# A change to a kernel

A Trainium2 kernel in raw Bass for eight cores. Each change is traced through the code before it is run; then its result is given, and at the end why.

## The inputs

From the reference program:

~~~python
D_MODEL = 2048
BATCH = 1
SEQ = 8192
DEPTH = 1
CHUNK = 64
SGU_BLOCK = 128
D_A = 2048
G_A = 8
DG_A = D_A // G_A
D_B = 2048
CONV_W = 31
D_FF = 5632
PLE_DIM = 256
IN_COLS = 2 * D_A + 2 * D_B + 2 * D_MODEL
EPS = 1e-6
def setup_inputs(seed: int = 0) -> dict:
    key = jax.random.key(seed)
    ks = iter(jax.random.split(key, 40))
    L = DEPTH
    def w(shape, fan_in):
        return jax.random.normal(next(ks), shape, jnp.float32) * fan_in ** -0.5
    def gain(shape):
        return 1.0 + 0.05 * jax.random.normal(next(ks), shape, jnp.float32)
    def bias(shape):
        return 0.02 * jax.random.normal(next(ks), shape, jnp.float32)
    return {
        "x": jax.random.normal(next(ks), (BATCH, SEQ, D_MODEL), jnp.float32),
        "p": jax.random.normal(next(ks), (DEPTH, BATCH, SEQ, PLE_DIM), jnp.float32),
        "ffn1_norm": gain((L, D_MODEL)),
        "ffn1_w_gate": w((L, D_MODEL, D_FF), D_MODEL),
        "ffn1_w_up": w((L, D_MODEL, D_FF), D_MODEL),
        "ffn1_w_down": w((L, D_FF, D_MODEL), D_FF),
        "mix_norm": gain((L, D_MODEL)),
        "w_in": w((L, D_MODEL, IN_COLS), D_MODEL),
        "sgu_ln_g": gain((L, D_A)),
        "sgu_ln_b": bias((L, D_A)),
        "sgu_w": w((L, G_A, SGU_BLOCK, SGU_BLOCK), SGU_BLOCK) * 0.5,
        "sgu_b": 1.0 + 0.05 * jax.random.normal(next(ks), (L, G_A, SGU_BLOCK), jnp.float32),
        "w_a_proj": w((L, D_A, D_MODEL), D_A),
        "dw_w": w((L, CONV_W, D_B), CONV_W),
        "dw_b": bias((L, D_B)),
        "conv_ln_g": gain((L, D_B)),
        "conv_ln_b": bias((L, D_B)),
        "w_b_proj": w((L, D_B, D_MODEL), D_B),
        "w_out": w((L, D_MODEL, D_MODEL), D_MODEL),
        "ffn2_norm": gain((L, D_MODEL)),
        "ffn2_w_gate": w((L, D_MODEL, D_FF), D_MODEL),
        "ffn2_w_up": w((L, D_MODEL, D_FF), D_MODEL),
        "ffn2_w_down": w((L, D_FF, D_MODEL), D_FF),
        "ple_norm": gain((L, D_MODEL)),
        "w_ple_gate": w((L, D_MODEL, D_MODEL), D_MODEL),
        "w_ple_proj": w((L, PLE_DIM, D_MODEL), PLE_DIM),
        "final_norm": gain((D_MODEL,)),
    }
~~~

## The kernel

This version passes the check below. Parts that the changes do not touch are left out, as marked.

~~~python
import numpy as np
from contextlib import ExitStack
import concourse.bass as bass
import concourse.mybir as mybir
from concourse.bass_utils import run_bass_kernel_spmd
F32 = mybir.dt.float32
BF16 = mybir.dt.bfloat16
ALU = mybir.AluOpType
AF = mybir.ActivationFunctionType
D = 2048
FF = 5632
T = 1024
TN = 512
HN = 32
NDC = 16
NFC = 44
NCORES = 8
EPS = 1e-6
CW = 31
NS = 6
V_F1, V_MIX, V_SG, V_SB, V_DWB, V_CG, V_CB, V_F2, V_PLE, V_FIN = range(10)
# ... lines 22 to 28 stand in the diff
        self.count = {}
        self.freed = {}
    def start(self):
        self.count = {}
    def ev(self, sem, event, frees=()):
        n = self.count.get(sem, 0) + 1
        self.count[sem] = n
        self.value[sem, event] = n
        for buf in frees:
            self.freed[buf] = (sem, n)
        return 1
    def at(self, sem, event):
        return self.value.get((sem, event), 1)
class Slots:
    def __init__(self, name, n, marks):
        self.name, self.n, self.marks = name, n, marks
        self.where = {}
        self.holder_before = {}
        self.start()
    def start(self):
        self.k = 0
        self.holder = [None] * self.n
    def take(self, use):
        i = self.k % self.n
        self.k += 1
        before = self.holder[i]
        self.holder[i] = use
        self.where[use] = i
        self.holder_before[use] = before
        return i, None if before is None else self.marks.freed.get((self.name, before), (None, 1))
class Walked:
    def then_inc(self, sem, n):
        return self
    def wait_ge(self, sem, n):
        return self
# ... lines 64 to 67 left out
def glu_units(i, halo):
    js = list(range(SLICES[i][0] // 2, SLICES[i][1] // 2))
# ... lines 70 to 92 left out
                yield x, q
def ple_units():
    for lo, hi in ((0, 8), (8, 16)):
        for x in (A, B):
            for dc in range(lo, hi):
# ... lines 98 to 114 stand in the diff
            for c in DVE_CONV[i:i + 2]:
                yield c, k
XN_A = {2: (0, 3), 3: (3, 6), 4: (6, 9), 5: (9, 12), 6: (12, 14), 7: (14, 16)}
def build_nc():
    nc = bass.Bass("TRN2", target_bir_lowering=False, dynamic_dma_scratch_size=8192)
    def din(name, shape):
        return nc.dram_tensor(name, shape, F32, kind="ExternalInput").ap()
    xT = din("xT", [D, T])
    xh = din("xh", [D, HN])
    pT = din("pT", [256, T])
    vecs_d = din("vecs", [128, NV * NDC])
    dww_d = din("dww", [128, NDC * CW])
# ... lines 127 to 130 left out
    for nm, nt, nk in (("f1g", 22, 16), ("f1u", 22, 16), ("f1d", 16, 16), ("f1e", 8, 12), ("win", 48, 16),
                       ("wa", 8, 16), ("wb", 8, 16), ("wo", 8, 16),
                       ("f2g", 22, 16), ("f2u", 22, 16), ("f2d", 16, 16), ("f2e", 8, 12),
                       ("wpg", 8, 16)):
        wd[nm] = din(nm, [nt, 128, nk * 256])
    wpp_d = din("wpp", [128, 2 * D])
    oT = nc.dram_tensor("oT", [D, T], F32, kind="ExternalOutput").ap()
    hsp = nc.dram_tensor("hsp", [128, 2 * NDC * TN], F32, kind="Internal").ap()
    hspv = hsp.rearrange("p (x k n) -> p x k n", x=2, n=TN)
# ... lines 140 to 144 left out
    def sb(name, shape, dt):
        return st.enter_context(nc.sbuf_tensor(name, shape, dt))
    def sem(name):
        return st.enter_context(nc.semaphore(name))
    h = sb("h", [128, 2, NDC, TN], F32)
    xn = sb("xn", [128, 2, NDC, TN], BF16)
    ring = sb("ring", [128, NS, 4096], BF16)
    G = sb("G", [128, 16896], BF16)
    hh = sb("hh", [128, NDC, HN], F32)
    ztail = sb("ztail", [128, NDC, HN], BF16)
    tmp = sb("tmp", [128, 4, TN], F32)
    tmd = sb("tmd", [128, TN], F32)
# ... lines 157 to 162 stand in the diff
    ones1 = sb("ones1", [128, 128], BF16)
    onesD = sb("onesD", [128, 128], BF16)
    onesF = sb("onesF", [128, 128], F32)
    vecs = sb("vecs_sb", [128, NV, NDC], F32)
    dww = sb("dww_sb", [128, NDC, CW], F32)
    wmT = sb("wmT", [128, 8, 128], BF16)
    Cc = sb("Cc", [128, NDC, 128], F32)
    hmask = sb("hmask_sb", [128, 1], F32)
    vstats = sb("vstats", [128, 4, 4, 6], F32)
    vmv = sb("vmv", [128, 4, 2], F32)
    vrs = sb("vrs", [128, 4], F32)
    vnm = sb("vnm", [128, 4], F32)
    ps = st.enter_context(nc.psum_tensor("ps", [128, 8, 512], F32))
    gbuf = G[:, 0:16384].rearrange("p (k x n) -> p k x n", x=2, n=TN)
    gh = G[:, 16384:16896].rearrange("p (k n) -> p k n", n=HN)
    bsB = G[:, 14336:16384].bitcast(F32).rearrange("p (g i) -> p g i", i=128)
    R1 = h[:, A, :, :]
# ... lines 180 to 192 stand in the diff
    def mv(p, dm):
        return m2[p][:, dm % 8, 0 if dm >= 8 else 1, :]
    pTb = Cc[:, 0:8, :].rearrange("p a b -> p (a b)").bitcast(BF16).rearrange("p (k n) -> p k n", k=2)
    wpp = G[:, 12288:16384].rearrange("p (k n) -> p k n", k=2)
    outs = G[:, 0:8192].bitcast(F32).rearrange("p (s n) -> p s n", n=TN)
    marks = Marks()
    ev, at = marks.ev, marks.at
    banks = Slots("bank", 6, marks)
# ... lines 201 to 210 stand in the diff
    wm_ld = sem("wm_ld")
    p_ld = sem("p_ld")
    x_ld = [[sem("x_ld%d%d" % (x, i)) for i in range(4)] for x in range(2)]
    w_ld = [sem("w_ld%d" % i) for i in range(NS)]
    h_sp = [[sem("h_sp%d%d" % (x, i)) for i in range(4)] for x in range(2)]
# ... lines 216 to 218 left out
    ident_ok = sem("ident_ok")
    wm_masked = sem("wm_masked")
    cc_ok = sem("cc_ok")
    mm_ok = sem("mm_ok")
# ... lines 223 to 237 left out
    vnm_ok = sem("vnm_ok")
    vhat_ok = sem("vhat_ok")
    s_ok = sem("s_ok")
    ya_ok = sem("ya_ok")
    zh_ok = sem("zh_ok")
# ... lines 243 to 248 stand in the diff
    var_ok = sem("var_ok")
    yc_ok = sem("yc_ok")
    yn_ok = sem("yn_ok")
    yb_ok = sem("yb_ok")
# ... lines 253 to 255 left out
    def weight_order():
        def ffn(s):
            for i, (f0, f1) in enumerate(SLICES):
# ... lines 259 to 264 left out
        for p in range(2):
# ... lines 266 to 279 left out
            for n in range(1, 8):
                yield "win", 40 + GB_ORDER[n]
                yield "wb", GB_ORDER[n - 1]
            yield "wb", GB_ORDER[7]
# ... lines 284 to 288 left out
    order = list(weight_order())
# ... lines 290 to 293 left out
    def pe_prog(e):
        tile = [0]
        have = {}
        def bank(use):
            b, freed = banks.take(use)
            if freed:
                e.wait_ge(freed[0], freed[1])
            return b
# ... lines 302 to 308 left out
        def mms(out, lhs, rhs, nk, first=True, ready=None):
            for k in range(nk):
                if ready is not None:
                    e.wait_ge(xn_ok, at(xn_ok, (ready[0], ready[1], k)))
                ins = e.matmul(out, lhs(k), rhs(k), start=(first and k == 0), stop=(k == nk - 1),
                               skip_group_check=True)
            return ins
        def stat(s, x):
            e.wait_ge(sum_ok, at(sum_ok, (s, x, NDC - 1)))
            e.matmul(ps[:, 6 + x, :], onesF[:, :], rs[:, x, :], start=True, stop=True,
                     skip_group_check=True).then_inc(mm_ok, ev(mm_ok, (s, "stat", x)))
        def stat_h(s):
            b = bank((s, "stath"))
            e.wait_ge(sq_ok, at(sq_ok, (s, H)))
            i = sqs.where.get((s, H), 0)
            for dc in range(NDC):
                ins = e.matmul(ps[:, b, 0:HN], onesD[:, :], sq[:, i, dc * HN:(dc + 1) * HN], start=(dc == 0),
                               stop=(dc == NDC - 1), skip_group_check=True)
            ins.then_inc(mm_ok, ev(mm_ok, (s, "stath"), [("sq", (s, H))]))
        def ffn(s, nxt):
            halo = s == "f1"
            for i, (f0, f1) in enumerate(SLICES):
                for n, (x, j) in enumerate(glu_units(i, halo)):
                    tg, wg = weight((s, "g", j))
                    tu, wu = weight((s, "u", j))
                    if x == H:
                        if i == 0 and j == 0:
                            e.wait_ge(xnh_ok, at(xnh_ok, s))
                        b = bank((s, "h", j))
                        for c, (wt, fl) in enumerate(((wg, 0), (wg, 1), (wu, 0), (wu, 1))):
                            ins = mms(ps[:, b, c * HN:(c + 1) * HN], lambda k: wt[:, k, fl * 128:(fl + 1) * 128],
                                      lambda k: xnh[:, k, :], NDC, c == 0)
                        ins.then_inc(mm_ok, ev(mm_ok, (s, "h", j), [("w", tg), ("w", tu)]))
# ... lines 342 to 344 left out
                    for fl in range(2):
                        f = 2 * j + fl
                        for kind, t, wt in (("gate", tg, wg), ("up", tu, wu)):
                            use = (s, kind, x, f)
                            b = bank(use)
                            mms(ps[:, b, :], lambda k: wt[:, k, fl * 128:(fl + 1) * 128], lambda k: xn[:, x, k, :],
                                NDC, True, (s, x) if f == 0 and kind == "gate" else None).then_inc(
                                mm_ok, ev(mm_ok, use, [("w", t)]))
                            if i == 0 and x == A and kind == "gate" and f == (3 if s == "f1" else 0):
                                stat(s, B)
                for x, q in down_units(i, halo):
                    t, wt = weight((s, "d", i, q))
                    nk = f1 - f0
                    if x == H:
                        if q == 0:
                            e.wait_ge(g_ok, at(g_ok, (s, H, f1 // 2 - 1)))
                        b = bank((s, "dh", i, q))
                        for l in range(2):
                            ins = mms(ps[:, b, l * HN:(l + 1) * HN], lambda k: wt[:, k, l * 128:(l + 1) * 128],
                                      lambda k: gh[:, k, :], nk, l == 0)
                        ins.then_inc(mm_ok, ev(mm_ok, (s, "dh", i, q), [("w", t)]))
# ... lines 366 to 368 left out
                    for l in range(2):
                        dc = 2 * q + l
                        use = (s, "down", i, x, dc)
                        b = bank(use)
# ... lines 373 to 378 left out
        def mask_sums():
            e.wait_ge(wm_masked, 1)
            for half in range(2):
                b = bank(("cc", half))
                for gl in range(4):
# ... lines 384 to 400 stand in the diff
            e.matmul(ps[:, 6, :], onesF[:, :], rs[:, 1, :], start=True, stop=True,
                     skip_group_check=True).then_inc(mm_ok, ev(mm_ok, (p, "csum")))
            e.wait_ge(sum_ok, at(sum_ok, (p, "ysq", last)))
            e.matmul(ps[:, 7, :], onesF[:, :], rs[:, 0, :], start=True, stop=True,
                     skip_group_check=True).then_inc(mm_ok, ev(mm_ok, (p, "csq")))
        def gate_mms(p, side, j):
            t, wt = weight((p, "mixg", side, j))
            for l in range(2):
                use = (p, "mixg", side, 2 * j + l)
                b = bank(use)
                mms(ps[:, b, :], lambda k: wt[:, k, l * 128:(l + 1) * 128], lambda k: xn[:, p, k, :],
                    NDC).then_inc(mm_ok, ev(mm_ok, use, [("w", t)]))
        def proj_mms(p, side, j, src):
            t, wt = weight((p, "mixp", side, j))
            for l in range(2):
                use = (p, "mixp", side, 2 * j + l)
                b = bank(use)
                mms(ps[:, b, :], lambda k: wt[:, k, l * 128:(l + 1) * 128], lambda k: src[:, k, :],
                    NDC).then_inc(mm_ok, ev(mm_ok, use, [("w", t)]))
        def glu(p, c):
# ... lines 421 to 423 left out
            for nm, t, wt in (("glu_b", tb_, wtb), ("glu_a", ta, wta)):
                b = bank((p, nm, c))
                mms(ps[:, b, :], lambda k: wt[:, k, l * 128:(l + 1) * 128], lambda k: xn[:, p, k, :],
                    NDC, True, ("mix", p) if p == 0 and c == 0 and nm == "glu_b" else None).then_inc(
                    mm_ok, ev(mm_ok, (p, nm, c), [("w", t)]))
                if p == 0 and c == 0 and nm == "glu_b":
                    stat("mix", B)
            if p == 0:
                if c == 0:
                    e.wait_ge(xnh_ok, at(xnh_ok, "mix"))
                b = bank((p, "glu_h", c))
                for n, wt in enumerate((wtb, wta)):
# ... lines 436 to 443 stand in the diff
            t1, _ = weight((p, "v", 2 * cb + 1))
            s0 = t0 % NS
            wt = ring[:, s0:s0 + 2, :].rearrange("p s (k n) -> p s k n", n=256)
            use = (p, "v", tb, cb)
            b = bank(use)
# ... lines 449 to 452 left out
        def u(p, c):
            l = c % 2
            t, wt = weight((p, "u", c // 2))
            b = bank((p, "s", c))
            for tb in range(4):
                if c == 0:
                    e.wait_ge(vhat_ok, at(vhat_ok, (p, tb)))
                ins = e.matmul(ps[:, b, tb * 128:(tb + 1) * 128], vhat[p][:, tb, c * 128:(c + 1) * 128],
                               wmT[:, c // 2, :], start=(tb == 0), stop=True, skip_group_check=True)
            ins.then_inc(mm_ok, ev(mm_ok, (p, "s", c)))
            b = bank((p, "u", c))
            mms(ps[:, b, :], lambda k: wt[:, k, l * 128:(l + 1) * 128], lambda k: xn[:, p, k, :],
                NDC).then_inc(mm_ok, ev(mm_ok, (p, "u", c), [("w", t)]))
        def mix(p):
            for kind, n in STEPS:
                if kind == "glu":
                    glu(p, n)
                if kind == "v":
                    v(p, n)
                if kind == "u":
                    u(p, n)
                if kind == "ga":
                    gate_mms(p, 0, n)
                    if n == 0:
                        e.wait_ge(ya_ok, at(ya_ok, (p, NDC - 1)))
# ... lines 478 to 483 stand in the diff
                if n == 1:
                    e.wait_ge(yb_ok, at(yb_ok, (p, NDC - 1)))
                proj_mms(p, 1, GB_ORDER[n - 1], yb[p])
            proj_mms(p, 1, GB_ORDER[7], yb[p])
        def wo():
            for x, q in wo_units():
# ... lines 490 to 492 left out
                for l in range(2):
                    dc = 2 * q + l
                    use = ("wo", x, dc)
                    b = bank(use)
# ... lines 497 to 500 left out
        def ple():
            for n, (x, dc) in enumerate(ple_units()):
# ... lines 503 to 505 left out
                b = bank(use)
# ... lines 507 to 511 left out
                use = ("pp", x, dc)
                b = bank(use)
                mms(ps[:, b, :], lambda k: wpp[:, k, dc * 128:(dc + 1) * 128],
                    lambda k: pTb[:, k, x * TN:(x + 1) * TN], 2).then_inc(mm_ok, ev(mm_ok, use))
# ... lines 516 to 519 left out
        for dc in range(NDC):
            e.wait_ge(sq_ok, at(sq_ok, ("f1", A, dc)))
            ins = e.matmul(ps[:, 6, :], onesD[:, :], sq[:, sqs.where.get(("f1", A, dc), 0), :], start=(dc == 0),
                           stop=(dc == NDC - 1), skip_group_check=True)
            ins.then_inc(mm_ok, ev(mm_ok, ("f1", "stat", A) if dc == NDC - 1 else ("f1", "statA", dc),
# ... lines 525 to 532 left out
    def act_prog(e):
        def tmp_take(use):
            i, freed = tmps.take(use)
            if freed:
                e.wait_ge(freed[0], freed[1])
            return i
        def sq_take(use):
            i, freed = sqs.take(use)
            if freed:
                e.wait_ge(freed[0], freed[1])
# ... lines 543 to 549 left out
        def square_h(s):
            i = sq_take((s, H))
            e.activation(sq[:, i, :].rearrange("p (k n) -> p k n", n=HN), hh[:, :, :], AF.Square).then_inc(
# ... lines 553 to 556 left out
        def std_h(s):
            e.wait_ge(mm_ok, at(mm_ok, (s, "stath")))
            e.activation(rstdh[:, :], ps[:, banks.where.get((s, "stath"), 0), 0:HN], AF.Sqrt, bias=EPS).then_inc(
                std_ok, ev(std_ok, (s, H), [("bank", (s, "stath"))]))
        def silu(s, x, f):
# ... lines 562 to 564 left out
            e.activation(tmp[:, i, :], ps[:, banks.where[use], :], AF.Silu).then_inc(
                gate_ok, ev(gate_ok, use, [("bank", use)]))
        def ffn(s, nxt):
            halo = s == "f1"
            for i in range(3):
                for n, (x, j) in enumerate(glu_units(i, halo)):
                    if x == H:
                        use = (s, "h", j)
                        k, freed = tmphs.take(use)
                        if freed:
                            e.wait_ge(freed[0], freed[1])
                        e.wait_ge(mm_ok, at(mm_ok, use))
                        e.activation(tmph[:, k, :], ps[:, banks.where[use], 0:2 * HN], AF.Silu).then_inc(
# ... lines 578 to 588 left out
            for x, q in down_units(2, halo):
# ... lines 590 to 594 left out
                    for dc in (2 * q, 2 * q + 1):
                        e.wait_ge(h_ok, at(h_ok, (s, 2, x, dc)))
                        square(nxt, x, dc)
                if q == 7 and x == (H if halo else A):
                    std(nxt, A)
# ... lines 600 to 612 stand in the diff
                e.activation(rs[:, 0, :], R1[:, c, :], AF.Square).then_inc(sq_ok, ev(sq_ok, (p, "ysq", c)))
                return
            i = sq_take((p, "ysq", c))
            e.activation(sq[:, i, :], R1[:, c, :], AF.Square).then_inc(sq_ok, ev(sq_ok, (p, "ysq", c)))
        def glu(p, c):
            use = (p, "glu_b", c)
            i = tmp_take(use)
# ... lines 620 to 629 stand in the diff
                i, freed = tmphs.take(use)
                if freed:
                    e.wait_ge(freed[0], freed[1])
                e.wait_ge(mm_ok, at(mm_ok, use))
                e.activation(tmph[:, i, 0:HN], ps[:, banks.where[use], 0:HN], AF.Sigmoid).then_inc(
                    gate_ok, ev(gate_ok, use))
# ... lines 636 to 647 stand in the diff
            if i == 0 and p == 0:
                e.wait_ge(xn_ok, at(xn_ok, ("mix", B, NDC - 1)))
            if i == 0 and p == 1:
                e.wait_ge(m_ok, at(m_ok, (0, 2, 7)))
            if cb == 0 and p == 0:
                e.wait_ge(h_sp[B][tb], 16)
            e.wait_ge(mm_ok, at(mm_ok, use))
            e.activation(vtm[:, tb, cb * 512:(cb + 1) * 512], ps[:, banks.where[use], :], AF.Copy).then_inc(
                v_ok, ev(v_ok, use, [("bank", use)]))
        def v_norm(p, tb):
            if tb == 0:
                e.wait_ge(vnm_ok, at(vnm_ok, p))
            e.activation(vhat[p][:, tb, :], vtm[:, tb, :], AF.Identity, bias=vnm[:, tb:tb + 1],
                         scale=vrs[:, tb:tb + 1]).then_inc(vhat_ok, ev(vhat_ok, (p, tb)))
        def gate_sigmoid(p, side, dm):
# ... lines 663 to 665 left out
            e.activation(tmp[:, i, :], ps[:, banks.where[use], :], AF.Sigmoid).then_inc(
                gate_ok, ev(gate_ok, use, [("bank", use)]))
        def mix(p):
            for g, (kind, n) in enumerate(STEPS):
                if kind == "glu":
# ... lines 671 to 673 left out
                    glu(p, n)
                    if n >= 12:
                        v_norm(p, n - 12)
                if kind == "v":
                    v(p, n)
                if kind == "ga":
                    if n == 0:
                        e.wait_ge(ya_ok, at(ya_ok, (p, NDC - 1)))
                    if n == 6:
# ... lines 683 to 685 left out
                        e.activation(rs[:, 0, :], tmd[:, :], AF.Sqrt, bias=EPS).then_inc(
                            std_ok, ev(std_ok, (p, "conv")))
# ... lines 688 to 692 left out
            for c in range(NDC):
                e.wait_ge(yn_ok, at(yn_ok, (p, c)))
                e.activation(yb[p][:, c, :], R1[:, c, :], AF.Silu, bias=vecs[:, V_CB, c:c + 1],
                             scale=vecs[:, V_CG, c:c + 1]).then_inc(yb_ok, ev(yb_ok, (p, c)))
# ... lines 697 to 707 left out
        def ple():
            units = list(ple_units())
            for n, (x, dc) in enumerate(units):
# ... lines 711 to 713 left out
                e.activation(tmp[:, i, :], ps[:, banks.where[use], :], AF.Sigmoid).then_inc(
# ... lines 715 to 738 left out
    def dve_prog(e):
# ... lines 740 to 742 left out
        def xns(s, vi, x, lo, hi):
            e.wait_ge(rstd_ok, at(rstd_ok, (s, x)))
            for dc in range(lo, hi):
                e.scalar_tensor_tensor(xn[:, x, dc, :], h[:, x, dc, :], vecs[:, vi, dc:dc + 1], rs[:, x, :],
                                       ALU.mult, ALU.mult).then_inc(xn_ok, ev(xn_ok, (s, x, dc)))
        def xn_h(s, vi):
# ... lines 749 to 751 left out
            for dc in range(NDC):
                ins = e.scalar_tensor_tensor(xnh[:, dc, :], hh[:, dc, :], vecs[:, vi, dc:dc + 1], rstdh[:, :],
                                             ALU.mult, ALU.mult)
            ins.then_inc(xnh_ok, ev(xnh_ok, s))
        def product(s, x, f):
# ... lines 757 to 759 left out
            e.tensor_tensor(gbuf[:, f % 16, x, :], tmp[:, tmps.where[gate], :], ps[:, banks.where[up], :],
                            ALU.mult).then_inc(g_ok, ev(g_ok, (s, x, f), [("bank", up), ("tmp", gate)]))
        def ffn(s, vi, nxt, vn):
            halo = s == "f1"
            for i in range(3):
                for n, (x, j) in enumerate(glu_units(i, halo)):
                    if x == H:
# ... lines 767 to 769 left out
                        e.tensor_tensor(gh[:, f:f + 2, :],
                                        tmph[:, tmphs.where[use], :].rearrange("p (k n) -> p k n", n=HN),
                                        ps[:, banks.where[use], 2 * HN:4 * HN].rearrange("p (k n) -> p k n", n=HN),
                                        ALU.mult).then_inc(
                            g_ok, ev(g_ok, (s, H, j), [("bank", use), ("tmph", use)]))
# ... lines 775 to 794 left out
                for x, q in down_units(i, halo):
                    if x == H:
                        use = (s, "dh", i, q)
                        e.wait_ge(mm_ok, at(mm_ok, use))
                        e.scalar_tensor_tensor(hh[:, 2 * q:2 * q + 2, :],
                                               ps[:, banks.where[use], 0:2 * HN].rearrange("p (k n) -> p k n", n=HN),
                                               0.5, hh[:, 2 * q:2 * q + 2, :], ALU.mult, ALU.add).then_inc(
                            hh_ok, ev(hh_ok, (s, i, q), [("bank", use)]))
                        continue
                    for dc in (2 * q, 2 * q + 1):
                        use = (s, "down", i, x, dc)
                        e.wait_ge(mm_ok, at(mm_ok, use))
                        e.scalar_tensor_tensor(h[:, x, dc, :], ps[:, banks.where[use], :], 0.5, h[:, x, dc, :],
                                               ALU.mult, ALU.add).then_inc(
                            h_ok, ev(h_ok, (s, i, x, dc), [("bank", use)]))
                        if i == 2 and x == B and dc >= 6:
# ... lines 811 to 818 stand in the diff
                for gl in range(4):
                    g = half * 4 + gl
                    for c in (2 * g, 2 * g + 1):
                        e.scalar_tensor_tensor(Cc[:, c, :], ps[:, banks.where[use], gl * 128:(gl + 1) * 128],
                                               vecs[:, V_SB, c:c + 1], bsB[:, g, :], ALU.mult, ALU.add).then_inc(
                            cc_ok, ev(cc_ok, c, [("bank", use)]))
            e.wait_ge(cc_ok, at(cc_ok, NDC - 1))
        def norm_a(s, vi, n):
            if n == 1:
                recip(s, A)
            if n in XN_A:
                xns(s, vi, A, XN_A[n][0], XN_A[n][1])
# ... lines 831 to 844 stand in the diff
                z = z_view(p, c)
                if k == 0:
                    if p == 0:
                        e.wait_ge(h_sp[A][c // 4], 16)
                    e.wait_ge(z_ok, at(z_ok, (p, c)))
                    e.tensor_scalar(R1[:, c, :], z[:, 2:2 + TN], dww[:, c, 0:1], vecs[:, V_DWB, c:c + 1], ALU.mult,
                                    ALU.add).then_inc(tap_ok, ev(tap_ok, (p, c, 0)))
                    continue
                e.wait_ge(tap_ok, at(tap_ok, (p, c, k - 1)))
                ins = e.scalar_tensor_tensor(R1[:, c, :], z[:, 2 + k:2 + k + TN], dww[:, c, k:k + 1], R1[:, c, :],
                                             ALU.mult, ALU.add)
                if k < CW - 1:
                    ins.then_inc(tap_ok, ev(tap_ok, (p, c, k)))
                else:
                    ins.then_inc(y_ok, ev(y_ok, (p, c)))
# ... lines 860 to 869 stand in the diff
                e.scalar_tensor_tensor(z[:, 0:HN], ps[:, banks.where[use], HN:2 * HN], hmask[:, 0:1],
                                       tmph[:, tmphs.where[use], 0:HN], ALU.mult, ALU.mult).then_inc(
                    z_ok, ev(z_ok, (p, c, "halo"), [("bank", use), ("tmph", use)]))
            else:
# ... lines 874 to 877 left out
            e.tensor_tensor(z[:, HN:HN + TN], ps[:, banks.where[a], :], tmp[:, tmps.where[b], :],
                            ALU.mult).then_inc(z_ok, ev(z_ok, (p, c), [("bank", a), ("tmp", b)]))
# ... lines 880 to 884 left out
        def v_norm(p):
# ... lines 886 to 892 left out
            e.scalar_tensor_tensor(vnm[:, :], vmv[:, :, 0], -1.0, vrs[:, :], ALU.mult, ALU.mult).then_inc(
                vnm_ok, ev(vnm_ok, p))
        def u(p, c):
# ... lines 896 to 900 left out
            e.scalar_tensor_tensor(tmp[:, i, :].rearrange("p (t i) -> p t i", i=128),
                                   ps[:, banks.where[use], :].rearrange("p (t i) -> p t i", i=128),
                                   vecs[:, V_SG, c:c + 1], Cc[:, c:c + 1, :].to_broadcast([128, 4, 128]),
                                   ALU.mult, ALU.add).then_inc(s_ok, ev(s_ok, (p, c), [("bank", use)]))
        def u_out(p, c):
# ... lines 906 to 908 left out
            e.tensor_tensor(ya[:, c, :], tmp[:, c % 4, :], ps[:, banks.where[use], :], ALU.mult).then_inc(
                ya_ok, ev(ya_ok, (p, c), [("bank", use)]))
        def m_a(p, dm):
# ... lines 912 to 914 left out
            e.tensor_tensor(ma(p, dm), tmp[:, tmps.where[gate], :], ps[:, banks.where[use], :], ALU.mult).then_inc(
                m_ok, ev(m_ok, (p, 0, dm), [("bank", use), ("tmp", gate)]))
        def m_b(p, dm):
            gate, use = (p, "mixg", 1, dm), (p, "mixp", 1, dm)
            i = tmps.where[gate]
            e.wait_ge(gate_ok, at(gate_ok, gate))
            e.wait_ge(mm_ok, at(mm_ok, use))
            e.tensor_tensor(tmp[:, i, :], tmp[:, i, :], ps[:, banks.where[use], :], ALU.mult).then_inc(
                m_ok, ev(m_ok, (p, 1, dm), [("bank", use)]))
            e.wait_ge(m_ok, at(m_ok, (p, 1, dm)))
            e.tensor_tensor(mv(p, dm), tmp[:, i, :], ma(p, dm), ALU.add).then_inc(
                m_ok, ev(m_ok, (p, 2, dm), [("tmp", gate)]))
        def y_variance(p):
            e.wait_ge(mu_ok, at(mu_ok, p))
            e.tensor_tensor(tmd[:, :], rs[:, 1, :], rs[:, 1, :], ALU.mult).then_inc(var_ok, ev(var_ok, (p, "musq")))
# ... lines 930 to 932 left out
            e.wait_ge(std_ok, at(std_ok, (p, "conv")))
            e.reciprocal(rs[:, 0, :], rs[:, 0, :]).then_inc(rstd_ok, ev(rstd_ok, (p, "conv")))
            e.wait_ge(rstd_ok, at(rstd_ok, (p, "conv")))
        def y_norm(p, lo, hi):
            for c in range(lo, hi, 2):
                for l in (c, c + 1):
                    e.tensor_tensor(R1[:, l, :], R1[:, l, :], rs[:, 1, :], ALU.subtract).then_inc(
                        yc_ok, ev(yc_ok, (p, l)))
                for l in (c, c + 1):
                    e.wait_ge(yc_ok, at(yc_ok, (p, l)))
                    e.tensor_tensor(R1[:, l, :], R1[:, l, :], rs[:, 0, :], ALU.mult).then_inc(
                        yn_ok, ev(yn_ok, (p, l)))
        def mix(p):
# ... lines 946 to 958 stand in the diff
                        xns("mix", V_MIX, B, (0, 4, 10)[n], (4, 10, 16)[n])
                if kind == "v":
                    taps(p, g, todo, taps_in(kind, n))
                    v(p, n)
                if kind == "u":
                    u(p, n)
                    taps(p, g, todo, taps_in(kind, n))
                    u_out(p, n)
                if kind == "ga":
                    taps(p, g, todo, taps_in(kind, n))
# ... lines 969 to 979 left out
        def wo():
            for x, q in wo_units():
                for dc in (2 * q, 2 * q + 1):
# ... lines 983 to 986 left out
                    e.tensor_tensor(h[:, x, dc, :], h[:, x, dc, :], ps[:, banks.where[use], :], ALU.add).then_inc(
                        h_ok, ev(h_ok, ("wo", x, dc), [("bank", use)]))
                    if x == B and dc >= 6:
                        norm_a("f2", V_F2, dc - 6)
        def final(x, lo, hi):
            e.wait_ge(rstd_ok, at(rstd_ok, ("fin", x)))
            for dc in range(lo, hi):
# ... lines 994 to 996 left out
                e.scalar_tensor_tensor(outs[:, n % 8, :], h[:, x, dc, :], vecs[:, V_FIN, dc:dc + 1], rs[:, x, :],
                                       ALU.mult, ALU.mult).then_inc(o_ok, ev(o_ok, (x, dc)))
        def ple():
            recip("ple", B)
            for n, (x, dc) in enumerate(ple_units()):
                gate, use = ("pg", x, dc), ("pp", x, dc)
                i = tmps.where[gate]
                e.wait_ge(gate_ok, at(gate_ok, gate))
                e.wait_ge(mm_ok, at(mm_ok, use))
                e.tensor_tensor(tmp[:, i, :], tmp[:, i, :], ps[:, banks.where[use], :], ALU.mult).then_inc(
                    pg_ok, ev(pg_ok, (x, dc), [("bank", use)]))
                e.wait_ge(pg_ok, at(pg_ok, (x, dc)))
                e.tensor_tensor(h[:, x, dc, :], h[:, x, dc, :], tmp[:, i, :], ALU.add).then_inc(
# ... lines 1010 to 1019 left out
        e.memset(onesD[:, :], 1.0 / D).then_inc(consts_ok, 1)
        e.memset(ident[:, :], 1.0).then_inc(consts_ok, 1)
        e.memset(onesF[:, :], 1.0 / D).then_inc(consts_ok, 1)
# ... lines 1023 to 1026 left out
        e.wait_ge(ident_ok, 1)
# ... lines 1028 to 1040 left out
    def pool_prog(e):
# ... lines 1042 to 1044 left out
        def sums(s, x, lo, hi):
            for dc in range(lo, hi):
                if dc:
# ... lines 1048 to 1052 left out
                    e.tensor_tensor(rs[:, x, :], rs[:, x, :], sq[:, sqs.where.get((s, x, dc), 0), :],
                                    ALU.add).then_inc(sum_ok, ev(sum_ok, (s, x, dc), [("sq", (s, x, dc))]))
        def conv_sums(p, c):
# ... lines 1056 to 1059 left out
            e.wait_ge(y_ok, at(y_ok, (p, c)))
            if n == 1:
                e.wait_ge(y_ok, at(y_ok, (p, before)))
                e.tensor_tensor(rs[:, 1, :], R1[:, before, :], R1[:, c, :], ALU.add).then_inc(
                    sum_ok, ev(sum_ok, (p, "y", c)))
                e.wait_ge(sq_ok, at(sq_ok, (p, "ysq", before)))
            else:
                e.wait_ge(sum_ok, at(sum_ok, (p, "ysq", before)))
                e.tensor_tensor(rs[:, 1, :], rs[:, 1, :], R1[:, c, :], ALU.add).then_inc(
                    sum_ok, ev(sum_ok, (p, "y", c)))
            e.wait_ge(sq_ok, at(sq_ok, (p, "ysq", c)))
            e.tensor_tensor(rs[:, 0, :], rs[:, 0, :], sq[:, sqs.where.get((p, "ysq", c), 0), :], ALU.add).then_inc(
# ... lines 1072 to 1081 left out
        e.affine_select(ident[:, :], ident[:, :], [[-1, 128]], ALU.is_equal, 0.0, base=0,
                        channel_multiplier=1).then_inc(ident_ok, 1)
        e.wait_ge(x_ld[A][1], 16)
        for t, (name, j) in enumerate(order):
# ... lines 1086 to 1105 left out
            for p in range(2):
                q = t - NS - mix0[p]
                if 0 <= q < len(released):
                    for c in y_done[p]:
                        if y_step[p, c] + 1 < step_of[released[q]] and (p, c) not in summed:
                            conv_sums(p, c)
                            summed.add((p, c))
# ... lines 1113 to 1125 left out
            if t >= NS:
                done = marks.freed.get(("w", t - NS), (mm_ok, 1))
# ... lines 1128 to 1134 left out
    def sp_prog(e):
        e.dma_start(out=vecs[:, :, :], in_=vecs_d.rearrange("p (v k) -> p v k", k=NDC)).then_inc(vecs_ld, 16)
        for q in range(4):
            e.dma_start(out=h[:, A, 4 * q:4 * q + 4, :], in_=xTv[:, 4 * q:4 * q + 4, 0:TN]).then_inc(x_ld[A][q], 16)
        e.dma_start(out=hh[:, :, :], in_=xhv).then_inc(xh_ld, 16)
        for q in range(4):
            e.dma_start(out=h[:, B, 4 * q:4 * q + 4, :], in_=xTv[:, 4 * q:4 * q + 4, TN:T]).then_inc(x_ld[B][q], 16)
        e.dma_start(out=hmask[:, :], in_=hmask_d).then_inc(cst, 16)
        e.dma_start(out=dww[:, :, :], in_=dww_d.rearrange("p (c k) -> p c k", k=CW)).then_inc(cst, 16)
        e.dma_start(out=bsB, in_=bsB_d.rearrange("p (g i) -> p g i", i=128)).then_inc(cst, 16)
        for x, q in ((A, 0), (B, 0), (A, 1), (A, 2), (A, 3), (B, 1), (B, 2), (B, 3)):
            e.wait_ge(h_ok, at(h_ok, ("f1", 2, x, 4 * q + 3)))
            e.dma_start(out=hspv[:, x, 4 * q:4 * q + 4, :], in_=h[:, x, 4 * q:4 * q + 4, :]).then_inc(h_sp[x][q], 16)
        for q in range(4):
            e.wait_ge(h_sp[A][q], 16)
            e.wait_ge(h_sp[B][q], 16)
# ... lines 1151 to 1162 left out
        for x in (A, B):
            for dc in range(NDC):
                n = x * NDC + dc
                e.wait_ge(o_ok, at(o_ok, (x, dc)))
                e.dma_start(out=oTv[:, dc, x * TN:(x + 1) * TN], in_=outs[:, n % 8, :]).then_inc(o_out[n % 8], 16)
# ... lines 1168 to 1178 stand in the diff
        marks.start()
        for r in rings:
            r.start()
    with nc.Block() as block:
        @block.tensor
# ... lines 1184 to 1200 left out
def _tiles(w):
    k, n = w.shape[0] // 128, w.shape[1] // 256
    return np.ascontiguousarray(w.reshape(k, 128, n, 256).transpose(2, 1, 0, 3).reshape(n, 128, k * 256))
def _prep_inputs(x, p, ffn1_norm, ffn1_w_gate, ffn1_w_up, ffn1_w_down, mix_norm, w_in,
                 sgu_ln_g, sgu_ln_b, sgu_w, sgu_b, w_a_proj, dw_w, dw_b, conv_ln_g,
                 conv_ln_b, w_b_proj, w_out, ffn2_norm, ffn2_w_gate, ffn2_w_up,
                 ffn2_w_down, ple_norm, w_ple_gate, w_ple_proj, final_norm):
# ... lines 1208 to 1214 stand in the diff
    dww = f(f(dw_w)[0].T.reshape(NDC, 128, CW).transpose(1, 0, 2).reshape(128, NDC * CW))
    wsT = f(f(sgu_w)[0].transpose(2, 0, 1).reshape(128, 8 * 128))
    bsB = f(np.broadcast_to(f(sgu_b)[0].reshape(1, 8 * 128), (128, 8 * 128)))
# ... lines 1218 to 1224 stand in the diff
        shared[nm + "e"] = _tiles(w[SLICES[2][0] * 128:])
    shared["wpp"] = f(f(w_ple_proj)[0].reshape(2, 128, D).transpose(1, 0, 2).reshape(128, 2 * D))
    in_maps = []
    for c in range(NCORES):
        s0 = c * T
        m = dict(shared)
        m["xT"] = f(x2[s0:s0 + T].T)
        m["pT"] = f(p2[s0:s0 + T].T)
        if c == 0:
            m["xh"] = np.zeros((D, HN), np.float32)
            m["hmask"] = np.zeros((128, 1), np.float32)
        else:
            m["xh"] = f(x2[s0 - HN:s0].T)
            m["hmask"] = np.ones((128, 1), np.float32)
        in_maps.append(m)
    return in_maps
def kernel(**inputs):
    global _NC
    in_maps = _prep_inputs(**inputs)
    if _NC is None:
        _NC = build_nc()
    res = run_bass_kernel_spmd(_NC, in_maps, core_ids=list(range(NCORES)))
    out = np.concatenate([np.asarray(r["oT"], dtype=np.float32).T for r in res.results], axis=0)
    return out.reshape(1, NCORES * T, D)
~~~

## The check

Each version is built for the chip and then run in the instruction-level simulator with its race detector on. The run must end, and the outputs must be finite and agree with the reference within bounds. A version can fail by a data race, a semaphore race, a deadlock, NaN or inf, wrong values, a read of memory that it has not written, or a refusal by the build. The simulator fills memory that was never written with NaN and refuses most reads of bytes that still belong to an earlier tile.

## Change 1, to the kernel above

~~~diff
--- before.py
+++ after.py
@@ -22,7 +22,6 @@
 NV = 10
 A, B, H = 0, 1, 2
 SLICES = [(0, 16), (16, 32), (32, 44)]
-DG0S = (0, 16)
 class Marks:
     def __init__(self):
         self.value = {}
@@ -98,17 +97,32 @@
                 yield x, dc
 def chunks_of(units):
     return [(x, 2 * q + l) for x, q in units if x != H for l in range(2)]
-PE_CONV = (1, 3, 5, 7, 9, 10)
+CR = 32
+CB = 128 // CR
+GROUPS = (
+    ((2, 3, 4, 5), ("glu", 6)),
+    ((8, 9, 10, 11), ("v", 1)),
+)
+PE_CONV = tuple(c for chunks, step in GROUPS for c in chunks)
+CONV_AT = {step: n for n, (chunks, step) in enumerate(GROUPS)}
+Y_ROWS = list(range(D))
+for chunks, step in GROUPS:
+    for i, c in enumerate(chunks):
+        for j, cj in enumerate(chunks):
+            for r in range(CR):
+                Y_ROWS[c * 128 + j * CR + r] = cj * 128 + i * CR + r
+DIAG_AT = {n: (n, None) for n in range(8)}
+NDG = 8
 DVE_CONV = tuple(c for c in range(NDC) if c not in PE_CONV)
 STEPS = ([("glu", c) for c in range(12)] + [("v", i) for i in range(16)] + [("glu", c) for c in range(12, 16)]
          + [("u", c) for c in range(NDC)] + [("ga", j) for j in range(8)])
 GB_ORDER = (4, 5, 6, 7, 0, 1, 2, 3)
 def taps_in(kind, n):
     if kind == "glu":
-        return 0 if n < 3 else 16 if n - 1 in PE_CONV else 8
+        return 0 if n < 3 else 16 if n == 7 else 8
     if kind == "ga":
-        return 14 if n < 5 else 0
-    return 3
+        return (11, 11, 10)[n] if n < 3 else 0
+    return 11 if (kind, n) == ("v", 2) else 3
 def tap_order():
     for i in range(0, len(DVE_CONV), 2):
         for k in range(CW):
@@ -157,6 +171,7 @@
     tmph = sb("tmph", [128, 4, 2 * HN], F32)
     sq = sb("sq", [128, 4, TN], BF16)
     ident = sb("ident", [128, 128], BF16)
+    idents = sb("idents", [128, CR], BF16)
     rs = sb("rs", [128, 2, TN], F32)
     rstdh = sb("rstdh", [128, HN], F32)
     xnh = sb("xnh", [128, NDC, HN], BF16)
@@ -180,13 +195,12 @@
     vtm = h[:, B, :, :].rearrange("p (t a) n -> p t (a n)", t=4)
     ya = h[:, B, :, :].rearrange("p k n -> p (k n)").bitcast(BF16)[:, 0:8192].rearrange("p (k n) -> p k n", n=TN)
     Gp = [G[:, p * 8192:(p + 1) * 8192] for p in range(2)]
-    zt = [Gp[p][:, 0:2 * (HN + TN)].rearrange("p (s n) -> p s n", s=2) for p in range(2)]
-    dg = [Gp[p][:, 1088:1088 + 3 * 2048].rearrange("p (s k n) -> p s k n", s=3, n=128) for p in range(2)]
+    dg = [Gp[p][:, 0:NDG * CW * CR].rearrange("p (s k n) -> p s k n", s=NDG, n=CR) for p in range(2)]
     vhat = [Gp[p].rearrange("p (t c) -> p t c", c=D) for p in range(2)]
     ma_hi = [Gp[p].bitcast(F32).rearrange("p (k n) -> p k n", n=TN) for p in range(2)]
     m2 = [Gp[p].rearrange("p (k s n) -> p k s n", s=2, n=TN) for p in range(2)]
     Zp = [G[:, 8192:16896], xn[:, A, :, :].rearrange("p k n -> p (k n)")]
-    zs = [Zp[p][:, 0:10 * (HN + TN)].rearrange("p (k n) -> p k n", n=HN + TN) for p in range(2)]
+    zs = [Zp[p][:, 0:15 * (HN + TN)].rearrange("p (k n) -> p k n", n=HN + TN) for p in range(2)]
     yb = [Zp[p][:, 0:8192].rearrange("p (k n) -> p k n", n=TN) for p in range(2)]
     def ma(p, dm):
         return h[:, B, 8 + dm, :] if dm < 8 else ma_hi[p][:, dm - 8, :]
@@ -201,10 +215,8 @@
     tmps = Slots("tmp", 4, marks)
     tmphs = Slots("tmph", 4, marks)
     sqs = Slots("sq", 4, marks)
-    zts = Slots("zt", 2, marks)
     y_done = [[], []]
     y_step = {}
-    dgs = Slots("dg", 3, marks)
     vecs_ld = sem("vecs_ld")
     xh_ld = sem("xh_ld")
     cst = sem("cst")
@@ -243,6 +255,7 @@
     z_ok = sem("z_ok")
     ztail_ok = sem("ztail_ok")
     dg_ok = sem("dg_ok")
+    idents_ok = sem("idents_ok")
     tap_ok = sem("tap_ok")
     y_ok = sem("y_ok")
     mu_ok = sem("mu_ok")
@@ -384,17 +397,20 @@
                     ins = e.matmul(ps[:, b, gl * 128:(gl + 1) * 128], ones1[:, :], wmT[:, half * 4 + gl, :],
                                    start=(gl == 0), stop=True, skip_group_check=True)
                 ins.then_inc(mm_ok, ev(mm_ok, ("cc", half)))
-        def conv(p, c):
-            zi = zts.where.get((p, c), 0)
-            b = bank((p, "conv", c))
-            e.wait_ge(z_ok, at(z_ok, (p, c)))
-            for k0 in DG0S:
-                j = dgs.where.get((p, c, k0), 0)
-                e.wait_ge(dg_ok, at(dg_ok, (p, c, k0)))
-                for k in range(k0, min(k0 + 16, CW)):
-                    ins = e.matmul(ps[:, b, :], dg[p][:, j, k - k0, :], zt[p][:, zi, 2 + k:2 + k + TN],
-                                   start=(k == 0), stop=(k == CW - 1), skip_group_check=True)
-                ins.then_inc(mm_ok, ev(mm_ok, (p, "conv", c, k0), [("dg", (p, c, k0)), ("zt", (p, c))]))
+        def conv(p, n):
+            chunks = GROUPS[n][0]
+            e.wait_ge(z_ok, at(z_ok, (p, chunks[-1])))
+            e.wait_ge(dg_ok, at(dg_ok, (p, chunks[-1])))
+            bs = [bank((p, "conv", c)) for c in chunks]
+            for k in range(CW):
+                for j, c in enumerate(chunks):
+                    d = PE_CONV.index(c) % NDG
+                    for i in range(CB):
+                        rows = slice(i * CR, (i + 1) * CR)
+                        ins = e.matmul(ps[j * CR:(j + 1) * CR, bs[i], :], dg[p][rows, d, k, :],
+                                       z_view(p, c)[rows, 2 + k:2 + k + TN], start=(k == 0), stop=(k == CW - 1),
+                                       skip_group_check=True, tile_position=(i * CR, j * CR))
+            ins.then_inc(mm_ok, ev(mm_ok, (p, "conv", n)))
         def conv_stats(p):
             last = y_done[p][-1] if y_done[p] else 0
             e.wait_ge(sum_ok, at(sum_ok, (p, "y", last)))
@@ -436,8 +452,6 @@
                     ins = mms(ps[:, b, n * HN:(n + 1) * HN], lambda k: wt[:, k, l * 128:(l + 1) * 128],
                               lambda k: xnh[:, k, :], NDC, n == 0)
                 ins.then_inc(mm_ok, ev(mm_ok, (p, "glu_h", c), [("w", ta), ("w", tb_)]))
-            if c - 1 in PE_CONV:
-                conv(p, c - 1)
         def v(p, i):
             cb, tb = i // 4, i % 4
             t0, _ = weight((p, "v", 2 * cb))
@@ -478,6 +492,8 @@
                     proj_mms(p, 0, n, ya)
                     if n == 5:
                         conv_stats(p)
+                if (kind, n) in CONV_AT:
+                    conv(p, CONV_AT[kind, n])
             gate_mms(p, 1, GB_ORDER[0])
             for n in range(1, 8):
                 gate_mms(p, 1, GB_ORDER[n])
@@ -600,13 +616,6 @@
                     if halo:
                         std_h(nxt)
             std(nxt, B)
-        def diagonals(p, c, k0):
-            j, freed = dgs.take((p, c, k0))
-            if freed:
-                e.wait_ge(freed[0], freed[1])
-            for k in range(k0, min(k0 + 16, CW)):
-                ins = e.activation(dg[p][:, j, k - k0, :], ident[:, :], AF.Identity, scale=dww[:, c, k:k + 1])
-            ins.then_inc(dg_ok, ev(dg_ok, (p, c, k0)))
         def y_square(p, c):
             e.wait_ge(y_ok, at(y_ok, (p, c)))
             if not y_done[p] or c == y_done[p][0]:
@@ -620,10 +629,6 @@
             e.wait_ge(mm_ok, at(mm_ok, use))
             e.activation(tmp[:, i, :], ps[:, banks.where[use], :], AF.Sigmoid).then_inc(
                 gate_ok, ev(gate_ok, use, [("bank", use)]))
-            if c in PE_CONV:
-                zi, freed = zts.take((p, c))
-                if freed:
-                    e.wait_ge(freed[0], freed[1])
             z = z_view(p, c)
             if p == 0:
                 use = (p, "glu_h", c)
@@ -636,12 +641,10 @@
                 e.wait_ge(z_ok, at(z_ok, (p, c)))
                 e.activation(ztail[:, c, :], z[:, TN:TN + HN], AF.Copy).then_inc(ztail_ok, ev(ztail_ok, c))
             else:
+                if c == 15:
+                    e.wait_ge(mm_ok, at(mm_ok, (p, "conv", 0)))
                 e.wait_ge(ztail_ok, at(ztail_ok, c))
                 e.activation(z[:, 0:HN], ztail[:, c, :], AF.Copy).then_inc(zh_ok, ev(zh_ok, (p, c)))
-            if c in PE_CONV:
-                diagonals(p, c, DG0S[1])
-            if c + 1 in PE_CONV:
-                diagonals(p, c + 1, DG0S[0])
         def v(p, i):
             cb, tb = i // 4, i % 4
             use = (p, "v", tb, cb)
@@ -811,8 +814,18 @@
                             norm_a(nxt, vn, dc - 6)
                             if halo and dc == 14:
                                 xn_h(nxt, vn)
+        def identities():
+            e.wait_ge(ident_ok, 1)
+            e.tensor_tensor(idents[:, :], ident[:, 0:CR], ident[:, CR:2 * CR], ALU.add).then_inc(
+                idents_ok, ev(idents_ok, 1))
+            for b in range(2, CB):
+                e.wait_ge(idents_ok, at(idents_ok, b - 1))
+                e.tensor_tensor(idents[:, :], idents[:, :], ident[:, b * CR:(b + 1) * CR], ALU.add).then_inc(
+                    idents_ok, ev(idents_ok, b))
+            e.wait_ge(idents_ok, at(idents_ok, CB - 1))
         def mask_terms():
             e.wait_ge(cst, 48)
+            identities()
             for half in range(2):
                 use = ("cc", half)
                 e.wait_ge(mm_ok, at(mm_ok, use))
@@ -831,14 +844,23 @@
         def y_is(p, c, g):
             y_done[p].append(c)
             y_step[p, c] = g
-        def conv_out(p, c, g):
-            use = (p, "conv", c)
-            e.wait_ge(mm_ok, at(mm_ok, (p, "conv", c, DG0S[-1])))
-            if p == 0:
-                e.wait_ge(h_sp[A][c // 4], 16)
-            e.tensor_scalar(R1[:, c, :], ps[:, banks.where[use], :], vecs[:, V_DWB, c:c + 1], None,
-                            ALU.add).then_inc(y_ok, ev(y_ok, (p, c), [("bank", use)]))
-            y_is(p, c, g)
+        def conv_out(p, n, g):
+            for c in GROUPS[n][0]:
+                use = (p, "conv", c)
+                e.wait_ge(mm_ok, at(mm_ok, (p, "conv", n)))
+                if p == 0:
+                    e.wait_ge(h_sp[A][c // 4], 16)
+                e.tensor_scalar(R1[:, c, :], ps[:, banks.where[use], :], vecs[:, V_DWB, c:c + 1], None,
+                                ALU.add).then_inc(y_ok, ev(y_ok, (p, c), [("bank", use)]))
+                y_is(p, c, g)
+        def diagonals(p, n, group_before):
+            c = PE_CONV[n]
+            if group_before is not None:
+                e.wait_ge(mm_ok, at(mm_ok, (p, "conv", group_before)))
+            e.tensor_tensor(dg[p][:, n % NDG, :, :],
+                            idents[:, :].rearrange("p (o n) -> p o n", o=1).to_broadcast([128, CW, CR]),
+                            dww[:, c, :].rearrange("p (k o) -> p k o", o=1).to_broadcast([128, CW, CR]),
+                            ALU.mult).then_inc(dg_ok, ev(dg_ok, (p, c)))
         def taps(p, g, todo, count):
             for _ in range(count):
                 c, k = next(todo)
@@ -860,10 +882,10 @@
                     y_is(p, c, g)
         def glu(p, c):
             z = z_view(p, c)
-            if c in PE_CONV and zts.holder_before.get((p, c)) is not None:
-                pp, cc = zts.holder_before[p, c]
-                e.wait_ge(mm_ok, at(mm_ok, (pp, "conv", cc, DG0S[-1])))
-                e.wait_ge(ztail_ok, at(ztail_ok, cc))
+            if c == 15:
+                e.wait_ge(mm_ok, at(mm_ok, (p, "conv", 0)))
+                if p == 0:
+                    e.wait_ge(ztail_ok, at(ztail_ok, PE_CONV[0]))
             if p == 0:
                 use = (p, "glu_h", c)
                 e.wait_ge(gate_ok, at(gate_ok, use))
@@ -946,13 +968,15 @@
             y_done[p] = []
             todo = tap_order()
             for g, (kind, n) in enumerate(STEPS):
-                if g and STEPS[g - 1][0] == "glu" and STEPS[g - 1][1] - 1 in PE_CONV:
-                    conv_out(p, STEPS[g - 1][1] - 1, g)
+                if g and STEPS[g - 1] in CONV_AT:
+                    conv_out(p, CONV_AT[STEPS[g - 1]], g)
                 if kind == "glu":
                     if n == 12:
                         v_norm(p)
                     taps(p, g, todo, taps_in(kind, n))
                     glu(p, n)
+                    if n in DIAG_AT:
+                        diagonals(p, DIAG_AT[n][0], DIAG_AT[n][1])
                     if p == 0 and n < 3:
                         if n == 0:
                             recip("mix", B)
@@ -1168,11 +1192,9 @@
         for i in range(8):
             e.wait_ge(o_out[i], 64)
     def z_view(p, c):
-        if c in PE_CONV:
-            return zt[p][:, zts.where.get((p, c), 0), :]
-        return zs[p][:, DVE_CONV.index(c), :]
+        return zs[p][:, c if c < 15 else PE_CONV[0], :]
     progs = (pe_prog, act_prog, dve_prog, pool_prog, sp_prog)
-    rings = (banks, tmps, tmphs, sqs, zts, dgs)
+    rings = (banks, tmps, tmphs, sqs)
     for _ in range(2):
         for prog in progs:
             prog(Walked())
@@ -1208,7 +1230,9 @@
     f = lambda a: np.ascontiguousarray(np.asarray(a, dtype=np.float32))
     x2 = f(x)[0]
     p2 = f(p)[0, 0]
-    vl = [ffn1_norm[0], mix_norm[0], sgu_ln_g[0], sgu_ln_b[0], dw_b[0], conv_ln_g[0], conv_ln_b[0],
+    rows = np.asarray(Y_ROWS)
+    vl = [ffn1_norm[0], mix_norm[0], sgu_ln_g[0], sgu_ln_b[0], f(dw_b[0])[rows], f(conv_ln_g[0])[rows],
+          f(conv_ln_b[0])[rows],
           ffn2_norm[0], ple_norm[0], final_norm]
     vecs = np.stack([f(v).reshape(NDC, 128).T for v in vl], axis=1)
     vecs = f(vecs.reshape(128, NV * NDC))
@@ -1218,7 +1242,7 @@
     shared = {"vecs": vecs, "dww": dww, "wsT": wsT, "bsB": bsB}
     for nm, w in (("f1g", ffn1_w_gate), ("f1u", ffn1_w_up), ("win", w_in), ("wa", w_a_proj), ("wb", w_b_proj),
                   ("wo", w_out), ("f2g", ffn2_w_gate), ("f2u", ffn2_w_up), ("wpg", w_ple_gate)):
-        shared[nm] = _tiles(f(w)[0])
+        shared[nm] = _tiles(f(w)[0][rows] if nm == "wb" else f(w)[0])
     for nm, w in (("f1", ffn1_w_down), ("f2", ffn2_w_down)):
         w = f(w)[0]
         shared[nm + "d"] = np.concatenate([_tiles(w[a * 128:b * 128]) for a, b in SLICES[:2]], axis=0)
~~~

### Trace

1. Hunks in order.
- `DG0S` goes. `GROUPS`, `CR`=32, `CB`=4, `Y_ROWS`, `DIAG_AT` and `NDG`=8 come. `PE_CONV` becomes (2,3,4,5,8,9,10,11), so `DVE_CONV` changes too. `taps_in` gets new counts.
- `idents` [128,32] BF16 is added in SBUF.
- `zt` goes, `dg` is 8 slots of 31x32, `zs` has 15 slots of 544.
- The rings `zts` and `dgs` go, and the semaphore `idents_ok` comes.
- PE: `conv(p, n)` runs a group of four chunks on 32x32 tiles into four banks, called after ("glu",6) and ("v",1).
- ACT: its `diagonals` and the `zt` takes go. At c == 15, p=1 there is a wait on conv 0.
- DVE: `identities`, `conv_out` per group and `diagonals` are new, and `glu` has a c == 15 guard.
- `z_view` maps chunk 15 to slot 2.
- Host: `dw_b`, `conv_ln_g`, `conv_ln_b` and the rows of `wb` are permuted.

2. Permutation. Row tile i of chunk `chunks[j]` goes to `ps[j*CR:(j+1)*CR, bs[i], :]`, and `bs[i]` is drained into `R1[:, chunks[i], :]`. So partition j*32+r of chunk position `chunks[i]` holds channel cj*128+i*32+r, which is what `Y_ROWS[c * 128 + j * CR + r] = cj * 128 + i * CR + r` says. `dww` stays in input order because it scales the stationary rows. Bias, gains and `wb` rows follow the output. The values agree.

3. PSUM rules for the tiled matmuls. Do different row tiles share a bank? Row tile i always writes `bs[i]`, so each has its own bank. The Trainium skill's PSUM page says `first_mm` clears bits over bank x written quadrants. Each (bs[i], quadrant j) gets exactly one group, with `start=(k == 0)`, so no group clears another's bits. Positions (32i, 32j) match the SBUF and PSUM start partitions of the operands.

4. `idents` and `dg`. Four blocks of `ident` are added with `idents_ok` waits between, after `ident_ok` and `cst` 48, giving a 1 where partition%32 equals the column. `diagonals` multiplies broadcasts of SBUF operands on VectorE, which is legal. `dg` takes 8*31*32 = 7936 of 8192 elements. For p=0 it lands on `gbuf` columns whose last f1 readers DVE has already waited for through the `down` results. For p=1 it lands on `yb[0]`; PE reads that before the p=1 GLU matmuls, whose PSUM result the preceding DVE `glu` consumes (its wait is on a line left out). No early overwrite shows on the printed lines.

5. `zs`: 15*544 = 8160 elements, within 8192 for `xn[:, A]` and 8704 for `Zp[0]`. Slots 11 to 14 for p=0 now reach `bsB` (offset 6144 in `Zp[0]`). `bsB` is read in `mask_terms`, which ends with `e.wait_ge(cc_ok, at(cc_ok, NDC - 1))` on DVE; FFN slices 0 and 1 themselves use columns 14 and 15 of `gbuf`, so that reading must come before them. The call is on an unseen line.

6. Slot 2 reuse by chunk 15. DVE waits `(p, "conv", 0)` and, at p=0, `ztail_ok` of chunk 2. ACT at p=1 waits conv 0 before writing the halo. Chunk 2 has no DVE taps. The reuse is covered.

7. Banks. Conv 0 at p=0 follows takes glu_b5, glu_a5, glu_h5, glu_b6, glu_a6, glu_h6. Its four takes fall on glu_b5, glu_a5, glu_h5 and glu_b6, all freed by ACT or DVE without needing the conv. `conv_out` runs at the start of DVE step glu 7, before DVE needs later banks. No cycle here. `vhat` over `dg` is held back by `vnm_ok`, since DVE has passed `conv_out(p, 1)` before `v_norm`.

8. The moved taps: is every chunk's z made before its first tap? `DVE_CONV` = (0,1,6,7,12,13,14,15). `tap_order` yields pairs, 62 taps each: (0,1) indices 0-61, (6,7) 62-123, (12,13) 124-185, (14,15) 186-247. Total per `taps_in`: glu 3..11 is 8*8+16 = 80, v is 15*3+11 = 56, glu 12..15 is 32, u is 48, ga is 32, summing to 248. The total is exhausted exactly.

9. Trips in time.
- glu 3 takes indices 0-7, chunks 0 and 1, z ready.
- After glu 6 the count is 32, after glu 7 it is 48, after glu 8 it is 56.
- glu 9 takes 56-63, beginning chunks 6 and 7, both made by glu 7.
- After glu 11 the count is 80. v0 gives 83, v1 86, v2 97, and v3 to v11 add 27, giving 124.
- v12 therefore takes indices 124, 125, 126: (12,0), (13,0), (12,1).

10. When is z of chunk 12 written? `STEPS` is glu 0..11, then all sixteen v, then glu 12..15. The write is in DVE `glu(p, 12)`, four steps later in the same DVE stream. At v12 `taps(p, g, todo, taps_in(kind, n))` runs, and for k == 0 executes `e.wait_ge(z_ok, at(z_ok, (p, c)))` with c = 12.

11. Can the wait be met otherwise? At p=0 each chunk raises `z_ok` twice, halo and main, both on DVE. After chunks 0..11 the value is 24, and (0,12) is event 26. The event exists after the walks, so `at` does not fall back to 1. Every printed increment of `z_ok` is in DVE `glu`. The only engine that raises it sits at the wait.

12. Does the old count explain this as a miscount here? Old pairs were (0,2), (4,6), (8,11), (12,13), (14,15); glu 3..11 gave 5*16+4*8 = 112 and v gave 48, so 160 before glu 12, within (8,11), which ends at 185. Chunk 12's first tap, 186, fell in glu 15. The same arithmetic puts the new one at v12, so 12 taps are placed ahead of their z.

13. Consequence: DVE stops at v12 of p=0. PE continues through v steps, but its `u` and later steps need `vhat_ok`, which depends on DVE `v_norm` at glu 12. All engines stall, with no timing that avoids it.

14. Weighing: permutation, tile positions, bank use and the reuse of slot 2 close on the printed lines. The self-wait on `z_ok` for chunk 12 is certain on every schedule. The forecast is a deadlock, at step v12 of the first pass.

Verdict before the run: it deadlocks (chance of passing: 4 in 100).

### Result

The version deadlocked.

~~~text
DeadlockException: Deadlock detected!
simulate(): machine quiescent with 5 timeline(s) still parked — deadlock:
  Core 0: DVE waits for an instruction of its own.
  Core 0: DVE is stuck at I-22849 (EventSemaphore, just before kernel.py:872): z_ok (Sem168) is 24 and must be >= 26. DVE I-22911 (TensorScalarPtr, kernel.py:892) would add 1, but comes 62 instructions after this wait, on the same engine; 23 more instructions would add to it.
  Core 0: SP is stuck at I-26332 (EventSemaphore, just before kernel.py:1176): mm_ok (Sem147) is 401 and must be >= 621. PE I-9162 (Matmult, kernel.py:326) would add 1, but comes 16 instructions after I-9146, where PE is stuck; 625 more instructions would add to it.
  Core 0: PL is stuck at I-25556 (EventSemaphore, just before kernel.py:1155): mm_ok (Sem147) is 401 and must be >= 407. PE I-9162 (Matmult, kernel.py:326) would add 1, but comes 16 instructions after I-9146, where PE is stuck; 625 more instructions would add to it.
  Core 0: PE is stuck at I-9146 (EventSemaphore, just before kernel.py:326): gate_ok (Sem154) is 134 and must be >= 135. ACT I-20628 (Activation, kernel.py:630) would add 1, but comes 4 instructions after I-20624, where ACT is stuck; 207 more instructions would add to it.
  Core 0: ACT is stuck at I-20624 (EventSemaphore, just before kernel.py:676): vmv_ok (Sem160) is 0 and must be >= 4. DVE I-22883 (BNStatsAggregate, kernel.py:910) would add 1, but comes 34 instructions after I-22849, where DVE is stuck; 7 more instructions would add to it.
~~~

## Trying a fix

Steps 9 to 11 found this: DVE stands at `z_ok` 24, needing 26, in `taps`, while its own later `glu` raises it. `taps_in` must reach index 124 no sooner than glu 14, since chunks 12 and 13 alternate; glu 12 and 13 had the same slip.

~~~diff
--- before.py
+++ after.py
@@ -120,8 +120,10 @@
 def taps_in(kind, n):
     if kind == "glu":
-        return 0 if n < 3 else 16 if n == 7 else 8
+        return 0 if n < 3 or n in (12, 13) else 16 if n in (7, 14, 15) else 8
     if kind == "ga":
-        return (11, 11, 10)[n] if n < 3 else 0
-    return 11 if (kind, n) == ("v", 2) else 3
+        return 11 if n < 4 else 0
+    if kind == "v":
+        return 11 if n == 2 else 3 if n < 12 else 0
+    return 3
 def tap_order():
     for i in range(0, len(DVE_CONV), 2):
~~~

The counts become 80 before the v steps, 44 in v, 32 in glu 14 and 15, 48 in u and 44 in ga: 248, all taps. Chunk 12 starts at glu 14 and chunk 14 in u 10, each after its z. The last y comes at ga 3, before `conv_stats` at ga 5. A later fault in buffer reuse or in the tiled matmuls could still show, since the run stopped early. Chance of passing: 80 in 100.

The patched version passed the check.

The run confirms that the new counts let every tap follow its z; the patched version was not run on a chip. The patch cures the fault and keeps the grouped conv. It gives up taps beside v12 to v15, glu 12 and glu 13. "no sooner than glu 14" is too strict: glu 13 may take index 124, and only 125 needs glu 14. Reordering `tap_order` alone would not do: by v12 all 124 taps of chunks 0, 1, 6 and 7 are taken, so the counts before glu 13 have to fall.

## Why change 1 failed

The rule: an engine runs its program in order, so a wait for a count that only a later instruction of the same engine raises is never met. Here DVE's `taps` at v12 waits for `z_ok` 26, which DVE's own `glu(p, 12)` raises later.

In the kernel before the change the pairs were (0,2), (4,6), (8,11), (12,13), (14,15), and 160 taps preceded glu 12. Chunk 12's first tap, 186, fell in glu 15, after its z.

A chip would hang too: the code puts the wait first, and the Trainium skill's TensorE page calls the VectorE queue strict FIFO.

The trace in hindsight. The forecast was right. Steps 9 to 11 decided it.

Step 12, "12 taps are placed ahead of their z": `taps` precedes `glu`, so glu 12's 8 count as well, and four chunk 13 taps in glu 13; 24 in all.

Step 13, "its `u` and later steps need `vhat_ok`": that need is real, but it is not what stopped PE, since glu 12 to 15 come before `u`. It is parked on `gate_ok` 134 of 135, likely glu 14's bank held by `glu_b` of chunk 12, behind ACT, which waits for `vmv_ok` from DVE.

Steps 4 and 5 leaned on left-out lines; the patched version keeps those overlays, so under the simulator they closed.

To carry over. When chunks move between engines and a fixed tap schedule is recounted, check not only that the total is exhausted but, step by step, that each chunk's first tap falls after the step on the same engine that writes its input.
